# A change to a kernel

A Trainium2 kernel in raw Bass. Each change is traced through the code before it is run; then its result is given, and at the end why.

## The inputs

From the reference program:

~~~python
D_MODEL = 1024
BATCH = 1
SEQ = 512
DEPTH = 2
CHUNK = 64
NORM_EPS = 1e-6
L2_EPS = 1e-6
D_FF = 2816
MACARON_WEIGHT = 0.5
DN_HEADS = 4
DN_HEAD_DIM = 128
DN_WIDTH = DN_HEADS * DN_HEAD_DIM
CONV_K = 4
SWA_Q_HEADS = 8
SWA_KV_HEADS = 2
SWA_GROUP = SWA_Q_HEADS // SWA_KV_HEADS
SWA_HEAD_DIM = 64
SWA_Q_WIDTH = SWA_Q_HEADS * SWA_HEAD_DIM
SWA_KV_WIDTH = SWA_KV_HEADS * SWA_HEAD_DIM
SWA_WINDOW = 128
WINDOW_CHUNKS = SWA_WINDOW // CHUNK
ROPE_THETA = 10000.0
MIX_SPLIT_SIZES = (DN_WIDTH, DN_WIDTH, DN_WIDTH, DN_WIDTH, DN_HEADS, DN_HEADS,
                   SWA_Q_WIDTH, SWA_KV_WIDTH, SWA_KV_WIDTH, D_MODEL, D_MODEL)
MIX_IN_WIDTH = sum(MIX_SPLIT_SIZES)
kernel_name = "hybrid_gdn_swa_macaron_block"
_drawn_inputs = setup_inputs
def setup_inputs(seed: int = 0) -> dict:
    key = jax.random.key(seed)
    ks = jax.random.split(key, 24)
    f32 = jnp.float32
    def dense(k, fan_in, fan_out):
        return jax.random.normal(k, (DEPTH, fan_in, fan_out), f32) * fan_in ** -0.5
    def gain(k, n):
        return 1.0 + 0.02 * jax.random.normal(k, (DEPTH, n), f32)
    dt = jnp.exp(jax.random.uniform(ks[10], (DEPTH, DN_HEADS), f32, math.log(1e-3), math.log(1e-1)))
    return {
        "x": jax.random.normal(ks[0], (BATCH, SEQ, D_MODEL), f32),
        "ffn1_pre_norm": gain(ks[1], D_MODEL),
        "ffn1_w_in": dense(ks[2], D_MODEL, 2 * D_FF),
        "ffn1_w_out": dense(ks[3], D_FF, D_MODEL),
        "ffn1_post_norm": gain(ks[4], D_MODEL),
        "mix_pre_norm": gain(ks[5], D_MODEL),
        "mix_w_in": dense(ks[6], D_MODEL, MIX_IN_WIDTH),
        "dn_conv_w": jax.random.normal(ks[7], (DEPTH, CONV_K, 3 * DN_WIDTH), f32) * CONV_K ** -0.5,
        "dn_a_log": jnp.log(jax.random.uniform(ks[8], (DEPTH, DN_HEADS), f32, 1.0, 16.0)),
        "dn_dt_bias": dt + jnp.log(-jnp.expm1(-dt)),
        "dn_out_norm": gain(ks[9], DN_HEAD_DIM),
        "swa_sinks": jax.random.normal(ks[11], (DEPTH, SWA_Q_HEADS), f32),
        "w_branch_a": dense(ks[12], DN_WIDTH, D_MODEL),
        "w_branch_b": dense(ks[13], SWA_Q_WIDTH, D_MODEL),
        "mix_w_out": dense(ks[14], D_MODEL, D_MODEL),
        "mix_post_norm": gain(ks[15], D_MODEL),
        "ffn2_pre_norm": gain(ks[16], D_MODEL),
        "ffn2_w_in": dense(ks[17], D_MODEL, 2 * D_FF),
        "ffn2_w_out": dense(ks[18], D_FF, D_MODEL),
        "ffn2_post_norm": gain(ks[19], D_MODEL),
    }
def setup_inputs(seed=0):
    import zlib
    import numpy as np
    out = dict(_drawn_inputs(seed))
    spreads = {}
    factors = {'ffn1_post_norm': 2.955,
     'dn_out_norm': 8.839,
     'swa_sinks': 8.0,
     'ffn2_pre_norm': 4.145,
     'ffn2_post_norm': 16.281,
     'mix_post_norm': 3.0}
    for name, (base, spread) in spreads.items():
        noise = np.random.default_rng([zlib.crc32(name.encode()), seed]).standard_normal(out[name].shape)
        drawn = base * np.exp(spread * noise) if base else spread * noise
        out[name] = jnp.asarray(drawn.astype(out[name].dtype))
    for name, factor in factors.items():
        out[name] = (out[name] * factor).astype(out[name].dtype)
    return out
~~~

## The kernel

This version passes the check below. Parts that the changes do not touch are left out, as marked.

~~~python
import concourse.bass as bass
from concourse import mybir
from contextlib import ExitStack
DEPTH, SEQ, D, FF = 2, 512, 1024, 2816
P = 128
KT = D // P
FT = FF // P
TT = SEQ // P
CH = 64
NCH = SEQ // CH
H = 4
EPS = 1e-6
DK_SCALE = float(P) ** -0.5
SWA_SCALE = float(CH) ** -0.5
RING = 4
RAWS = 2
A_CHUNKS = KT // 2
# ... lines 18 to 28 left out
LAYER_TILES = 2 * FFN_TILES + M_TILES
# ... lines 30 to 32 left out
GROUPS = FT // 2
FIRST, FINAL = 1, GROUPS - 1
UNITS = 7
FAST = FINAL * UNITS
# ... lines 37 to 43 stand in the diff
def ends(L, n):
    return L == DEPTH - 1 and n == 2
def m_unit(j):
    return UNIT_M + (4 * j if j < 16 else 64 + 2 * (j - 16) if j < 20 else 72 + 4 * (j - 20) if j < 48 else 184 + (j - 48))
# ... lines 48 to 169 left out
    def at(self, layer, n):
        return layer * self.per + (n + self.grant)
def trunk(nc, wstream, swstream, xin, xtin, par, gpost, consts, rope, out):
# ... lines 173 to 175 left out
    with ctx:
# ... lines 177 to 179 left out
        def at(name, shape, off, dt=f32):
            return nc.alloc_sbuf_tensor_at(name, shape, dt, offset=base + int(off))
        X_AT, HHI_AT, HLO_AT = 0, 16 * kb, 60 * kb
# ... lines 183 to 185 left out
        uhi = at("uhi", [P, KT, SEQ], 104 * kb, f32r)
        ulo = at("ulo", [P, KT, SEQ], 120 * kb, f32r)
# ... lines 188 to 190 left out
        tmp = at("tmp", [P, 6, SEQ], 184 * kb)
# ... lines 192 to 204 left out
        rb = small("rb", SEQ)
# ... lines 206 to 221 left out
        S = at("S", [P, H, P], 48 * kb)
# ... lines 223 to 244 left out
        hf = at("hf", [P, FT, SEQ], HLO_AT)
        uf = at("uf", [P, KT, SEQ], 76 * kb)
# ... lines 247 to 272 left out
        def bank(b, lo=0, n=SEQ, p0=0, p1=P):
            return ps[p0:p1, b * SEQ + lo:b * SEQ + lo + n]
# ... lines 275 to 277 left out
        def sem(name, per, grant=0):
            return Signal(ctx.enter_context(nc.semaphore(name)), per, grant)
# ... lines 280 to 282 left out
        gemm_done = sem("gemm_done", LAYER_UNITS, 16)
        tile_read = sem("tile_read", LAYER_TILES, 8)
# ... lines 285 to 287 left out
        xt_in = [sem(f"xt_in{i}", 0) for i in range(KT)]
        half_in, half_hi, half_lo = sem("half_in", 0), sem("half_hi", 0), sem("half_lo", 0)
        diag_done, rb_made, rb_out = sem("diag_done", 0), sem("rb_made", 0), sem("rb_out", 0)
        silu_scaled, h_scaled = sem("silu_scaled", 0), sem("h_scaled", 0)
# ... lines 292 to 305 left out
        u_lo = sem("u_lo", 48, 16)
        m_read = sem("m_read", 38)
        ff_tanh = sem("ff_tanh", 4)
        h_hi = sem("h_hi", 2 * FT)
        h_lo = sem("h_lo", 2 * FT)
        w_in = [[sem(f"w_in{i}_{a}", 16 * FINAL) for a in range(2)] for i in range(4)]
# ... lines 312 to 318 stand in the diff
        gate1, gate2, y22_done, y21_done, h1_done, h2_done = \
            (sem(n, 2 * FINAL) for n in ("gate1", "gate2", "y22_done", "y21_done", "h1_done", "h2_done"))
        gs1_done, gs2_done, hs_done = sem("gs1_done", 0), sem("gs2_done", 0), sem("hs_done", 0)
# ... lines 322 to 417 left out
        def pc(layer, col, n=1):
# ... lines 419 to 423 left out
        def turned_at(h, k, lo=0, n=2 * P):
            return bank(4 * h + 2 * (k // 4) + k % 2, (k % 4) // 2 * 2 * P + lo, n)
        def stage_gain(st, L, k):
            return pc(L, G_PRE[st] + k)
        block = ctx.enter_context(nc.Block())
        @block.sync
        def _(sp):
            def load_xt(k):
                sp.dma_start(xT[:, k, :], xtin[k]).then_inc(xt_in[k].h, 16)
            sp.dma_start(prm[:, 0:KT], par[:, 0:KT]).then_inc(g0_in.h, 16)
# ... lines 434 to 440 left out
            sp.dma_start(prm[:, KT:], par[:, KT:]).then_inc(par_in.h, 16)
            sp.dma_start(con[:, 0:P], consts[:, 0:P]).then_inc(id_in.h, 16)
            for k in range(6, KT):
# ... lines 444 to 456 left out
            def ffn(L, f):
                c, unit = CHUNK_A[f], UNIT_A[f]
                load(L, c, c)
                for g in range(FIRST, GROUPS):
# ... lines 461 to 464 left out
                    else:
                        sp.wait_ge(*of_unit(unit_done, L, f, unit_no(g, Q_A) - LO_SLOTS))
                    load_part(L, f, g, W_11, whole(f, g, Q_A))
                    if g == 1:
                        if (L, f) == (0, 0):
                            sp.wait_ge(u_lo.h, u_lo.at(0, 0))
# ... lines 471 to 474 left out
                        sp.wait_ge(*of_group(sum3, L, f, g - 1))
                    load_part(L, f, g, W_12, r12[:, :, :])
                    if g == 1:
# ... lines 478 to 484 stand in the diff
                    load_part(L, f, g, W_22, r22[g % 2])
                    if g == 1:
                        sp.wait_ge(gemm_done.h, gemm_done.at(L, unit + 8))
                    else:
                        sp.wait_ge(*of_unit(unit_done, L, f, unit_no(g, Q_A2) - LO_SLOTS))
                    load_part(L, f, g, W_21, whole(f, g, Q_A2))
# ... lines 491 to 498 left out
            for L in range(DEPTH):
                ffn(L, 0)
                for j in range(M_CHUNKS):
                    load(L, CHUNK_M + j, CHUNK_M + j, 512 if j + 3 in HALVES else 1024)
                    if j == 12:
# ... lines 504 to 507 left out
                        for a in range(2):
                            h = slice(CH * a, CH * a + CH)
# ... lines 510 to 527 left out
        def _(pe):
# ... lines 529 to 543 left out
            def first_group(L, st, c):
                for h in range(2):
                    u0, cols = 16 * (st - 1) + 8 * h, slice(2 * P * h, 2 * P * h + 2 * P)
                    for s in range(4):
                        if h == 0:
                            pe.wait_ge(split_done.h, split_done.at(L, c + s + 1))
                        for pair in ((0, 1), (2, 3)) if s == 0 else (range(4),):
                            for i in range(2):
                                k = 2 * s + i
                                pe.wait_ge(u_lo.h, u_lo.at(L, u0 + k + 1))
                                for m in pair:
                                    if h == 0 and k == 0:
                                        pe.wait_ge(u_lo.h, u_lo.at(L, u0 + (3, 4, 7, 8)[m]))
# ... lines 557 to 564 left out
            def head_group():
                for s in range(4):
                    for i in range(2):
# ... lines 568 to 575 left out
                        pe.wait_ge(u_lo.h, u_lo.at(0, 2 * (k + 1) - 16))
# ... lines 577 to 590 left out
            def out_stage(L, n, c, kn, shi, slo, before):
                def part(k, t):
# ... lines 593 to 616 left out
                part(end[0], 3).then_inc(gemm_done.h, 1)
                for k in end[1:]:
                    last = part(k, 2)
# ... lines 620 to 622 left out
                for k in end[1:]:
                    last = part(k, 3)
# ... lines 625 to 627 left out
            def chunk(L, c, s, outs, ks, bhi, blo, k0, kn, before=None):
                pe.wait_ge(split_done.h, split_done.at(L, c + 1))
                for m, o in enumerate(outs):
                    if before is not None:
                        before(m)
                    for i, k in enumerate(ks):
                        last = mm3(o, s, i * len(outs) + m, bhi[:, k, :], blo[:, k, :], k == k0, k == kn - 1)
                    last.then_inc(gemm_done.h, 1)
            def tokens_of(u, k):
                if u in (Q_D, Q_B, Q_C, Q_C2):
                    i = {Q_D: S_3, Q_B: S_2, Q_C: S_1, Q_C2: S_4}[u]
                    return chi[i][:, k, :], clo[i][:, k, :]
                row = {Q_A: 0, Q_A2: 4, Q_D2: 4}[u] + k
                cols = slice(2 * P, 4 * P) if u == Q_D2 else slice(0, 2 * P)
                return uhi[:, row, cols], ulo[:, row, cols]
            def product(f, g, u):
                hi, lo = operand(f, g, u)
                b = role(g, {Q_A: 0, Q_D: 3, Q_B: 1, Q_A2: 0, Q_C: 2, Q_D2: 3, Q_C2: 2}[u])
                for i in range(2):
                    o = bank(b, 2 * P * i, 2 * P)
                    for k in range(4):
                        lh, ll = hi[:, k, i * P:(i + 1) * P], lo[:, k, i * P:(i + 1) * P]
                        bhi, blo = tokens_of(u, k)
                        pe.matmul(o, lh, bhi, start=u in (Q_A, Q_D) and i == 0 and k == 0, stop=False, skip_group_check=True)
                        pe.matmul(o, lh, blo, start=False, stop=False, skip_group_check=True)
                        last = pe.matmul(o, ll, bhi, start=False, stop=True, skip_group_check=True)
                return last
            def fast_group(L, f, g):
                def combined(i):
# ... lines 657 to 662 stand in the diff
                if g == 2:
                    pe.wait_ge(tile_read.h, tile_read.at(L, TILE_A[f] + 4))
                elif g > 2:
                    pe.wait_ge(*of_group(gate1, L, f, g - 2))
                product(f, g, Q_A).then_inc(unit_done.h, 1)
                pe.wait_ge(*of_unit(unit_lo, L, f, unit_no(g, Q_D)))
                combined(S_3)
                if g > 2:
                    pe.wait_ge(*of_group(y21_done, L, f, g - 2))
                product(f, g, Q_D).then_inc(unit_done.h, 1)
                pe.wait_ge(*of_unit(unit_lo, L, f, unit_no(g, Q_B)))
                combined(S_2)
                pe.wait_ge(*of_move(SEED_B, L, f, g))
                product(f, g, Q_B).then_inc(unit_done.h, 1)
                pe.wait_ge(*of_unit(unit_lo, L, f, unit_no(g, Q_A2)))
                product(f, g, Q_A2).then_inc(unit_done.h, 1)
                pe.wait_ge(*of_unit(unit_lo, L, f, unit_no(g, Q_C)))
                combined(S_1)
                pe.wait_ge(*of_move(SEED_C, L, f, g))
                product(f, g, Q_C).then_inc(unit_done.h, 1)
                pe.wait_ge(*of_unit(unit_lo, L, f, unit_no(g, Q_D2)))
                pe.wait_ge(*of_move(KEPT_D, L, f, g))
                product(f, g, Q_D2).then_inc(unit_done.h, 1)
                pe.wait_ge(*of_unit(unit_lo, L, f, unit_no(g, Q_C2)))
                combined(S_4)
                pe.wait_ge(*of_group(y22_done, L, f, g))
                product(f, g, Q_C2).then_inc(unit_done.h, 1)
# ... lines 690 to 709 left out
            def mixer(L):
# ... lines 711 to 914 left out
                for j in range(3, 48):
# ... lines 916 to 927 left out
                    elif j >= 40:
                        grp, i = (j - 40) // 2, j % 2
                        y = (ybhi, yblo) if grp < 2 else (yahi, yalo)
                        def before(m, grp=grp, i=i):
                            if i == 0 and grp == 0:
                                pe.wait_ge(m_read.h, m_read.at(L, 34 + m + 1))
                            elif i == 0:
                                pe.wait_ge(tile_read.h, tile_read.at(L, TILE_M + 4 * grp + m - 4 + 1))
# ... lines 936 to 940 left out
                def before_out(k, b):
# ... lines 942 to 945 left out
                    else:
                        pe.wait_ge(tile_read.h, tile_read.at(L, TILE_M + 12 + b + 1))
# ... lines 948 to 954 left out
        def _(act):
            def split(s, slot_free, cols=1024):
                act.wait_ge(raw_ready[s].h, slot_free[0])
                act.wait_ge(gemm_done.h, slot_free[1])
                act.activation(whi[:, s, 0:cols], raw[:, s % RAWS, 0:cols], ACT.Copy).then_inc(hi_done.h, 1)
# ... lines 960 to 990 left out
            def u_round(L, st, h):
                for k in range(KT):
                    act.wait_ge(turned.h, turned.at(L, 8 * (st - 1) + 4 * h + 3 + k // 4))
                    if k >= 2:
                        act.wait_ge(u_lo.h, u_lo.at(L, 16 * (st - 1) + 8 * h + k - 1))
                    act.activation(uhi[:, k, 2 * P * h:2 * P * h + 2 * P], turned_at(h, k), ACT.Copy, scale=stage_gain(st, L, k)) \
# ... lines 997 to 1023 left out
            def unit_round(L, f, g, u):
                n = unit_no(g, u)
                if u in (Q_A, Q_A2, Q_C2):
                    i = {Q_A: W_11, Q_A2: W_21, Q_C2: W_22}[u]
                    act.wait_ge(*of_part(i, L, f, g))
                else:
                    act.wait_ge(*of_group({Q_D: sum3, Q_B: sum22, Q_C: sum11, Q_D2: sum4}[u], L, f, g))
                if n >= HI_SLOTS:
                    act.wait_ge(*of_unit(unit_done, L, f, n - HI_SLOTS))
                elif n == 0 and (L, f) == (0, 0):
# ... lines 1034 to 1045 stand in the diff
                act.wait_ge(*of_unit(unit_done, L, f, unit_no(g, Q_A)))
                if g == 2:
                    free_of_first(L, f)
# ... lines 1049 to 1057 stand in the diff
                act.wait_ge(*of_unit(unit_done, L, f, unit_no(g, Q_B)))
                if g > 2:
                    act.wait_ge(*of_group(h1_done, L, f, g - 2))
                act.activation(bank(role(g, 2)), bank(role(g, 1)), ACT.Copy).then_inc(moved.h, 1)
                act.activation(tmp[:, 0, :], bank(role(g, 1)), ACT.Copy).then_inc(moved.h, 1)
# ... lines 1063 to 1068 stand in the diff
                else:
                    act.wait_ge(*of_unit(unit_done, L, f, unit_no(g, Q_A2)))
                    act.activation(tmp[:, 4, :], bank(role(g, 0)), ACT.Tanh, scale=0.5).then_inc(tanh_done.h, 1)
            def second_tanh(L, f, g):
                if (L, f) == (0, 0):
                    act.wait_ge(gs2_done.h, g)
                else:
                    act.wait_ge(*of_group(y21_done, L, f, g))
                if g > 1:
                    act.wait_ge(*of_group(h2_done, L, f, g - 1))
                act.activation(tmp[:, 5, :], tmp[:, 0, :], ACT.Tanh, scale=0.5).then_inc(tanh_done.h, 1)
            def first_out(L, f):
# ... lines 1081 to 1087 stand in the diff
            def h_round(L, f, k):
                free = {0: Q_D, 1: Q_B, 2: Q_C, 3: Q_C2}.get(k // 4, Q_C2)
                act.wait_ge(*of_unit(unit_done, L, f, unit_no(FINAL, free)))
                if k < 2:
                    act.wait_ge(tile_read.h, tile_read.at(L, TILE_A[f] + 4))
                else:
                    act.wait_ge(*of_group(h2_done, L, f, k // 2))
                act.activation(hhi[:, k, :], hf[:, k, :], ACT.Copy, scale=0.5).then_inc(h_hi.h, 1)
            def ffn(L, f):
                ub, last = UNIT_A[f] + 4 * A_CHUNKS, CHUNK_A[f] + A_CHUNKS
                def out_split(i):
                    c = last + i
                    if i < 4:
# ... lines 1101 to 1121 stand in the diff
                    unit_round(L, f, g, Q_D2)
                    unit_round(L, f, g, Q_C2)
                    keep_b(L, f, g)
# ... lines 1125 to 1127 left out
                    first_tanh(L, f, g)
                    if g < FINAL:
                        unit_round(L, f, g + 1, Q_A)
                        unit_round(L, f, g + 1, Q_D)
                    else:
                        out_split(0)
                        out_split(1)
                        second_tanh(L, f, g)
                        out_split(2)
                        h_round(L, f, 2)
                for i in range(3, B_CHUNKS):
                    out_split(i)
                    h_round(L, f, i)
                    if i == 13 and f == 0:
                        act.activation(bab[:, :].rearrange("p (k c) -> p k c", c=16)[:, :, 0:8], pc(L, C_BA, 64).rearrange("p (k c) -> p k c", c=8),
                                       ACT.Copy).then_inc(ba_hi.h, 1)
                boundary(L, 2 * f, CHUNK_A[f] + A_CHUNKS + B_CHUNKS, ub + B_CHUNKS - LAST)
            def mixer(L):
                def ready(step, b):
                    act.wait_ge(misc[b].h, misc[b].at(L, USE[step, b] + 1))
                def do(step):
                    k = step[0]
                    if k == "evac" and step[1] < 38:
# ... lines 1151 to 1155 left out
                        if i >= 22:
                            act.activation(gates[:, i - 22, :], bank(b), ACT.Tanh, scale=0.5).then_inc(m_read.h, 1)
                        else:
# ... lines 1159 to 1166 left out
                            act.activation(dst, chunks(bank(b)) if 12 <= i < 16 else bank(b), ACT.Copy).then_inc(m_read.h, 1)
                    elif k == "conv":
# ... lines 1169 to 1173 left out
                        act.activation(tmp[:, 4 + i % 2, :], cv[:, h, 0:SEQ], ACT.Copy, scale=pc(L, C_CONV + 4 * i)).then_inc(tap0.h, 1)
                    elif k == "silu":
                        i = step[1]
                        act.wait_ge(conv_done.h, conv_done.at(L, i + 1))
                        act.activation(tmp[:, i % 2, :], tmp[:, 4 + i % 2, :], ACT.Tanh, scale=0.5).then_inc(c_tanh.h, 1)
# ... lines 1179 to 1234 left out
                    elif k == "invp":
# ... lines 1236 to 1238 left out
                        act.activation(block_cols(Pm[:, 8 * i:8 * i + 8, :], lev, 0), half_cols(bank(b, 0, 256), lev),
                                       ACT.Copy).then_inc(misc_out[b].h, 1)
                    elif k == "zcp":
# ... lines 1242 to 1246 left out
                        act.activation(Zf[CH:P, :, CH:P], Z[CH:P, :, :], ACT.Copy).then_inc(zf_copied.h, 1)
# ... lines 1248 to 1284 left out
                    elif k == "sc":
# ... lines 1286 to 1291 left out
                        for b4 in range(4):
                            last = act.activation(pexp[n % 2][:, b4, 0:w], bank(5, b4 * P, w), ACT.Exp, bias=mneg[:, b4:b4 + 1],
                                                  scale=SWA_SCALE, accum_out=sm[:, b4:b4 + 1])
# ... lines 1295 to 1308 left out
                    elif k == "so":
                        t = step[1]
                        if t:
                            ready(step, 7)
                            for h in range(H):
                                last = act.activation(tmp[:, 2, h * P:(h + 1) * P], bank(7, h * P, P), ACT.Copy,
                                                      scale=exs[:, 4 * t + h:4 * t + h + 1])
# ... lines 1316 to 1394 left out
        def _(dve):
            dve.sem_inc(split_done.h, 4)
            dve.sem_inc(tile_read.h, 8)
# ... lines 1398 to 1408 left out
            def y_mean(L, n, t):
                w = 1.0 if n == 1 else 4.0
                dve.wait_ge(ysq_done.h, ysq_done.at(L, 4 * n + t + 1))
                dve.tensor_scalar(msy[:, t:t + 1], ssy[:, t:t + 1], w / D, w * EPS, ALU.mult, ALU.add).then_inc(msy_done.h, 1)
# ... lines 1413 to 1423 left out
            def x_add(L, n, t):
# ... lines 1425 to 1427 left out
                for half in range(2):
                    dve.wait_ge(yg_done.h, yg_done.at(L, 8 * n + 2 * t + half + 1))
                    xt = x[:, t, half * SEQ:(half + 1) * SEQ]
                    dve.scalar_tensor_tensor(xt, slot_of(t, half), ry[:, t:t + 1], xt, ALU.mult, ALU.add).then_inc(x_new.h, 1)
            def x_mean(L, st, t):
                dve.wait_ge(xsq_done.h, xsq_done.at(L, 4 * (st - 1) + t + 1))
                dve.tensor_scalar(msx[:, t:t + 1], ssx[:, t:t + 1], 1.0 / D, EPS, ALU.mult, ALU.add).then_inc(msx_done.h, 1)
            def u_rest(L, st, h):
                for k in range(KT):
                    c = slice(2 * P * h, 2 * P * h + 2 * P)
                    dve.wait_ge(u_hi.h, u_hi.at(L, 16 * (st - 1) + 8 * h + k + 1))
                    dve.scalar_tensor_tensor(ulo[:, k, c], turned_at(h, k), stage_gain(st, L, k), uhi[:, k, c].bitcast(f32), ALU.mult,
                                             ALU.subtract).then_inc(u_lo.h, 1)
# ... lines 1441 to 1470 left out
            def sum_3(L, f, g):
                dve.wait_ge(*of_part(W_12, L, f, g))
                dve.wait_ge(*of_part(W_22, L, f, g))
                if g > 1:
                    dve.wait_ge(*of_unit(unit_done, L, f, unit_no(g, Q_D) - LO_SLOTS))
                dve.tensor_tensor(whole(f, g, Q_D), r12[:, :, :], r22[g % 2], ALU.add).then_inc(sum3.h, 1)
            def sum_11(L, f, g):
                dve.wait_ge(*of_part(W_11, L, f, g))
                dve.wait_ge(*of_part(W_12, L, f, g))
                if g > 1:
                    dve.wait_ge(*of_unit(unit_done, L, f, unit_no(g, Q_C) - LO_SLOTS))
                dve.tensor_tensor(whole(f, g, Q_C), r12[:, :, :], whole(f, g, Q_A), ALU.add).then_inc(sum11.h, 1)
            def sum_22(L, f, g):
                dve.wait_ge(*of_group(sum11, L, f, g))
                dve.wait_ge(*of_part(W_22, L, f, g))
                if g > 1:
                    dve.wait_ge(*of_unit(unit_done, L, f, unit_no(g, Q_B) - LO_SLOTS))
                else:
                    dve.wait_ge(gemm_done.h, gemm_done.at(L, UNIT_A[f] + 4))
                dve.tensor_tensor(whole(f, g, Q_B), whole(f, g, Q_C), r22[g % 2], ALU.add).then_inc(sum22.h, 1)
            def sum_4(L, f, g):
                dve.wait_ge(*of_group(sum22, L, f, g))
                dve.wait_ge(*of_part(W_21, L, f, g))
                if g > 1:
                    dve.wait_ge(*of_unit(unit_done, L, f, unit_no(g, Q_D2) - LO_SLOTS))
                else:
                    dve.wait_ge(gemm_done.h, gemm_done.at(L, UNIT_A[f] + 16))
                dve.tensor_tensor(whole(f, g, Q_D2), whole(f, g, Q_B), whole(f, g, Q_A2), ALU.add).then_inc(sum4.h, 1)
            def unit_rest(L, f, g, u):
                hi, lo = operand(f, g, u)
                dve.wait_ge(*of_unit(unit_hi, L, f, unit_no(g, u)))
                if u == Q_C2:
                    if g == 1:
                        dve.wait_ge(gemm_done.h, gemm_done.at(L, UNIT_A[f] + 4))
                    else:
                        dve.wait_ge(*of_unit(unit_done, L, f, unit_no(g, u) - LO_SLOTS))
                dve.tensor_tensor(lo, whole(f, g, u), hi.bitcast(f32), ALU.subtract).then_inc(unit_lo.h, 1)
# ... lines 1508 to 1524 stand in the diff
                dve.wait_ge(c_hi.h, c_hi.at(L, 4 * f + i + 1))
                dve.tensor_tensor(clo[i][:, :, :], cf[i][:, :, :], chi[i][:, :, :].bitcast(f32), ALU.subtract).then_inc(c_lo.h, 1)
            def y22(L, f, g):
                dve.wait_ge(*of_unit(unit_done, L, f, unit_no(g, Q_C)))
                dve.wait_ge(*of_move(KEPT_D, L, f, g))
                dve.tensor_tensor(tmp[:, 1, :], bank(role(g, 2)), tmp[:, 1, :], ALU.subtract).then_inc(y22_done.h, 1)
            def y21(L, f, g):
                dve.wait_ge(*of_unit(unit_done, L, f, unit_no(g, Q_D2)))
                dve.wait_ge(*of_move(KEPT_R, L, f, g))
                dve.tensor_tensor(tmp[:, 0, :], bank(role(g, 3)), tmp[:, 0, :], ALU.subtract).then_inc(y21_done.h, 1)
                if (L, f) == (0, 0):
                    dve.wait_ge(*of_group(y21_done, L, f, g))
                    dve.tensor_tensor(wide(tmp[:, 0, :]), wide(tmp[:, 0, :]), rb_half(1), ALU.mult).then_inc(gs2_done.h, 1)
            def rb_half(i):
                return rb[:, 256 * i:256 * i + 256].rearrange("p (a c) -> p a c", a=1).to_broadcast([P, 2, 256])
            def scaled_a(L, f, g):
                dve.wait_ge(*of_unit(unit_done, L, f, unit_no(g, Q_A2)))
                dve.tensor_tensor(wide(tmp[:, 2, :]), wide(bank(role(g, 0))), rb_half(0), ALU.mult).then_inc(gs1_done.h, 1)
            def first_gate(L, f, g):
                dve.wait_ge(*of_tanh(1, L, f, g))
                source = tmp[:, 2, :] if (L, f) == (0, 0) else bank(role(g, 0))
                dve.scalar_tensor_tensor(tmp[:, 4, :], tmp[:, 4, :], 1.0, source, ALU.add, ALU.mult).then_inc(gate1.h, 1)
            def h_half(g, i):
                return hf[:, 2 * g:2 * g + 2, 256 * i:256 * i + 256]
            def first_h(L, f, g):
                dve.wait_ge(*of_unit(unit_done, L, f, unit_no(g, Q_C2)))
                dve.wait_ge(*of_group(gate1, L, f, g))
                if (L, f) == (0, 0):
                    dve.tensor_tensor(wide(tmp[:, 4, :]), wide(tmp[:, 4, :]), wide(bank(role(g, 2))), ALU.mult).then_inc(hs_done.h, 1)
                    dve.wait_ge(hs_done.h, 2 * g - 1)
                    dve.tensor_tensor(h_half(g, 0), wide(tmp[:, 4, :]), rb_half(0), ALU.mult).then_inc(h1_done.h, 1)
                else:
                    dve.tensor_tensor(h_half(g, 0), wide(tmp[:, 4, :]), wide(bank(role(g, 2))), ALU.mult).then_inc(h1_done.h, 1)
            def second_h(L, f, g):
                dve.wait_ge(*of_tanh(2, L, f, g))
                dve.scalar_tensor_tensor(tmp[:, 5, :], tmp[:, 5, :], 1.0, tmp[:, 0, :], ALU.add, ALU.mult).then_inc(gate2.h, 1)
                dve.wait_ge(*of_group(gate2, L, f, g))
                if (L, f) == (0, 0):
                    dve.tensor_tensor(tmp[:, 5, :], tmp[:, 5, :], tmp[:, 1, :], ALU.mult).then_inc(hs_done.h, 1)
                    dve.wait_ge(hs_done.h, 2 * g)
                    dve.tensor_tensor(h_half(g, 1), wide(tmp[:, 5, :]), rb_half(1), ALU.mult).then_inc(h2_done.h, 1)
                else:
                    dve.tensor_tensor(h_half(g, 1), wide(tmp[:, 5, :]), wide(tmp[:, 1, :]), ALU.mult).then_inc(h2_done.h, 1)
            def first_out(L, f):
                if (L, f) == (0, 0):
# ... lines 1570 to 1592 stand in the diff
                   .then_inc(h_lo.h, 1)
            def ffn(L, f):
                last = CHUNK_A[f] + A_CHUNKS
# ... lines 1596 to 1621 stand in the diff
                    if g < FINAL:
                        sum_3(L, f, g + 1)
                        sum_11(L, f, g + 1)
# ... lines 1625 to 1627 left out
                    if (L, f) == (0, 0):
                        scaled_a(L, f, g)
                    first_gate(L, f, g)
                    y22(L, f, g)
                    if g < FINAL:
                        sum_22(L, f, g + 1)
                        unit_rest(L, f, g + 1, Q_A)
                    else:
                        split(L, last, last % RING)
                    y21(L, f, g)
                    if g < FINAL:
                        unit_rest(L, f, g + 1, Q_D)
                        sum_4(L, f, g + 1)
                    else:
                        split(L, last + 1, (last + 1) % RING)
                        first_h(L, f, g)
                        second_h(L, f, g)
# ... lines 1645 to 1655 left out
            def mixer(L):
# ... lines 1657 to 1662 left out
                def do(step):
# ... lines 1664 to 1670 left out
                    elif k == "gprep":
# ... lines 1672 to 1674 left out
                        dve.tensor_tensor(gb_t[:, :].rearrange("p (t c) -> p t c", c=4), bav[:, :, 4:8], dt, ALU.add).then_inc(g_dve.h, 1)
# ... lines 1676 to 1679 left out
                        dve.tensor_scalar(beta[:, :], beta[:, :], 0.5, 0.5, ALU.mult, ALU.add).then_inc(g_dve.h, 1)
# ... lines 1681 to 1688 left out
                    elif k == "evac" and step[1] >= 38:
# ... lines 1690 to 1692 left out
                        if i < 46:
# ... lines 1694 to 1697 left out
                            dve.scalar_tensor_tensor(m1[i // 4][:, i % 4, :], gates[:, 8 + i, :], 1.0, bank(b), ALU.add, ALU.mult) \
                               .then_inc(tile_read.h, 1)
                        else:
# ... lines 1701 to 1703 left out
                            dve.scalar_tensor_tensor(tmp[:, i % 4, :], gates[:, i, :], 1.0, bank(b), ALU.add, ALU.mult).then_inc(tile_read.h, 1)
                            if i % 4 == 3:
                                for q in range(i - 3, i + 1):
                                    dve.wait_ge(tile_read.h, tile_read.at(L, TILE_M + 8 + q + 1))
                                    dve.tensor_tensor(tmp[:, q % 4, :], tmp[:, q % 4, :], m1[q // 4][:, q % 4, :], ALU.add).then_inc(mg_done.h, 1)
# ... lines 1709 to 1732 left out
                    elif k == "lq":
                        dve.wait_ge(ssq_done.h, ssq_done.at(L, 4))
                        dve.tensor_scalar(eqs[:, :], ssq[:, :], P * EPS, 4 * P * EPS * EPS, ALU.mult, ALU.add).then_inc(eq_done.h, 1)
                        dve.wait_ge(eq_done.h, eq_done.at(L, 1))
                    elif k == "knorm":
                        dve.wait_ge(ssk_done.h, ssk_done.at(L, 4))
                        dve.tensor_scalar(msk[:, :], ssk[:, :], 0.25, EPS, ALU.mult, ALU.add).then_inc(msk_done.h, 1)
# ... lines 1740 to 1794 left out
                    elif k == "invd":
# ... lines 1796 to 1804 left out
                        for odd, v, b in zip((1, 0), (Z, Zt), bs):
                            p1 = CH if v is Zt and lev == TOP else P
                            part = block_cols(v[0:p1, s8, :], lev, odd)
# ... lines 1808 to 1821 left out
                    elif k == "rope":
# ... lines 1823 to 1832 left out
                        if i < 4:
                            dve.tensor_tensor(attn_in(i), chunks(swapped_at(i)), chunks(tmp[:, i % 2, :]), ALU.add).then_inc(roped.h, 1)
                        else:
                            dve.tensor_tensor(tmp[:, 0, :], swapped_at(i), tmp[:, 0, :], ALU.add).then_inc(k_roped.h, 1)
                    elif k == "sc":
# ... lines 1838 to 1843 left out
                        dve.tensor_tensor(mneg[:, 4:8], pc(L, C_SINK, 4), mneg[:, 0:4], ALU.add).then_inc(sc_max.h, 1)
# ... lines 1845 to 1888 left out
                    elif k == "on":
                        t = step[1]
                        dve.wait_ge(sso_done.h, sso_done.at(L, t + 1))
                        dve.scalar_tensor_tensor(mo[:, 4 * t:4 * t + 4], sso[:, 4 * t:4 * t + 4], 1.0 / P, eqs[:, 4 * t:4 * t + 4],
                                                 ALU.mult, ALU.add).then_inc(mo_done.h, 1)
# ... lines 1894 to 1903 left out
                    elif k == "zsilu":
                        i = step[1]
                        dve.wait_ge(z_tanh.h, z_tanh.at(L, i + 1))
                        dve.scalar_tensor_tensor(z[:, i, :], tmp[:, i % 2, :], 1.0, z[:, i, :], ALU.add, ALU.mult).then_inc(z_done.h, 1)
# ... lines 1908 to 1926 left out
            def head_rest(k):
                dve.wait_ge(u_hi.h, u_hi.at(0, 2 * (k + 1) - 16))
                dve.scalar_tensor_tensor(ulo[:, k, :], xT[:, k, :], stage_gain(0, 0, k), uhi[:, k, :].bitcast(f32), ALU.mult,
                                         ALU.subtract).then_inc(u_lo.h, 2)
# ... lines 1931 to 1939 left out
                head_rest(k)
            split(0, 2, 2)
            for k in range(6, KT):
# ... lines 1943 to 1951 stand in the diff
                linked[0] = 0
                ffn(L, 0)
                mixer(L)
# ... lines 1955 to 1957 left out
        def _(pool):
# ... lines 1959 to 1981 left out
            def mixer(L):
                def level_mask(i, lev):
                    s8 = slice(8 * i, 8 * i + 8)
                    pool.tensor_tensor(Cs[:, s8, :], NN[:, s8, 0:CH], many(con[:, K_LEV + 64 * (lev - LEVELS[0]):][:, 0:64], 8),
                                       ALU.mult).then_inc(c_done.h, 1)
                def do(step):
# ... lines 1988 to 2008 left out
                    elif k == "invp":
                        i, lev = step[1], step[2]
                        s8 = slice(8 * i, 8 * i + 8)
# ... lines 2012 to 2023 left out
                pool.wait_ge(u_lo.h, u_lo.at(L, 16))
# ... lines 2025 to 2028 left out
                for j in range(M_CHUNKS):
# ... lines 2030 to 2037 left out
                    if j == 47:
                        pool.wait_ge(mg_done.h, mg_done.at(L, 8))
                        pool.wait_ge(gemm_done.h, gemm_done.at(L, m_unit(44)))
                        pool.wait_ge(x_out.h, x_out.at(L, 16))
                        pool.wait_ge(x_out2.h, x_out2.at(L, 16))
                        pool.sem_inc(pool_begun.h, 1)
# ... lines 2044 to 2074 stand in the diff
ACT_LINKS = 2
POOL_LINKS = 1
def constants():
# ... lines 2078 to 2094 left out
    for n, lev in enumerate(LEVELS):
# ... lines 2096 to 2181 left out
~~~

## The check

Each version is built for the chip and then run in the instruction-level simulator with its race detector on. The run must end, and the outputs must be finite and agree with the reference within bounds. A version can fail by a data race, a semaphore race, a deadlock, NaN or inf, wrong values, a read of memory that it has not written, or a refusal by the build. The simulator fills memory that was never written with NaN and refuses most reads of bytes that still belong to an earlier tile. The race detector takes semaphore waits and drains, with what follows from them, as order. Queue order serves between TensorE's matmuls and transposes, except in the row-tile case below; on another engine it does not order a compute instruction's write after an earlier compute instruction's read, whatever the distance. It also counts as data races, when nothing orders them, two engines on one PSUM bank and 32-partition quadrant, reads included; two matmuls from different row tiles of one tiling mode into one bank and quadrant; and two Pool instructions in which different Q7 cores both read or both write the same 16 partitions, the cores being counted from each operand's start partition. A wait on an engine's compute instruction covers its earlier compute instructions. Most reads of SBUF or PSUM bytes last written under another tensor's name are refused, padding included.

## Change 1, to the kernel above

~~~diff
--- before.py
+++ after.py
@@ -37,7 +37,8 @@
 LO_SLOTS, HI_SLOTS = 8, 5
 Q_A, Q_D, Q_B, Q_A2, Q_C, Q_D2, Q_C2 = range(UNITS)
 W_11, W_12, W_22, W_21 = range(4)
-S_3, S_2, S_4, S_1 = range(4)
+S_3, S_2, S_1, S_4 = range(4)
+MADE = (1, 2, 4, 3)
 SEED_B, KEPT_D, SEED_C, KEPT_R = range(4)
 def unit_no(g, u):
     return UNITS * (g - 1) + u
@@ -312,7 +313,7 @@
         sum11, sum22 = sem("sum11", 2 * FINAL), sem("sum22", 2 * FINAL)
         sum3, sum4 = sem("sum3", 2 * FINAL), sem("sum4", 2 * FINAL)
         unit_hi, unit_lo, unit_done = sem("unit_hi", 2 * FAST), sem("unit_lo", 2 * FAST), sem("unit_done", 2 * FAST)
-        u_whole = sem("u_whole", 8)
+        u_whole, u_sum = sem("u_whole", 4), sem("u_sum", 4)
         c_sum, c_hi, c_lo = sem("c_sum", 8), sem("c_hi", 8), sem("c_lo", 8)
         moved = sem("moved", 8 * FINAL)
         tanh_done = sem("tanh_done", 4 * FINAL)
@@ -478,7 +479,8 @@
                         sp.wait_ge(gemm_done.h, gemm_done.at(L, unit))
                     elif g == 2:
                         sp.wait_ge(gemm_done.h, gemm_done.at(L, unit + 16))
-                        sp.wait_ge(u_whole.h, u_whole.at(L, 4 * f + 2))
+                        if (L, f) == (0, 0):
+                            sp.wait_ge(u_whole.h, u_whole.at(0, 1))
                     else:
                         sp.wait_ge(*of_unit(unit_lo, L, f, unit_no(g - 2, Q_C2)))
                         sp.wait_ge(*of_group(sum22, L, f, g - 2))
@@ -657,6 +659,7 @@
                     if g == 1:
                         pe.wait_ge(c_lo.h, c_lo.at(L, 4 * f + i + 1))
                 if g == 1:
+                    pe.wait_ge(u_whole.h, u_whole.at(L, 2 * f + 2))
                     for i in (1, 2):
                         pe.matmul(bank(role(g, i)), uhi[:, 4, 0:P], uhi[:, 4, :], start=True, stop=True, skip_group_check=True)
                 pe.wait_ge(*of_unit(unit_lo, L, f, unit_no(g, Q_A)))
@@ -1034,12 +1037,17 @@
                     act.wait_ge(u_lo.h, u_lo.at(0, 0))
                 else:
                     act.wait_ge(gemm_done.h, gemm_done.at(L, UNIT_A[f] + (0, 12, 12, 16, 16)[n]))
-                    if n == 4:
-                        act.wait_ge(u_whole.h, u_whole.at(L, 4 * f + 2))
+                    if n == 4 and (L, f) == (0, 0):
+                        act.wait_ge(u_whole.h, u_whole.at(0, 1))
                 act.activation(operand(f, g, u)[0], whole(f, g, u), ACT.Copy).then_inc(unit_hi.h, 1)
             def combined_round(L, f, i):
-                act.wait_ge(c_sum.h, c_sum.at(L, 4 * f + i + 1))
+                act.wait_ge(c_sum.h, c_sum.at(L, 4 * f + MADE[i]))
                 act.activation(chi[i][:, :, :], cf[i][:, :, :], ACT.Copy).then_inc(c_hi.h, 1)
+            def second_half_whole(L, f):
+                for k in range(KT):
+                    last = act.activation(uf[:, k, 256:512], turned_at(1, k), ACT.Copy, scale=stage_gain(2 * f, L, k))
+                    if k % 4 == 3:
+                        last.then_inc(u_whole.h, 1)
             def free_of_first(L, f):
                 act.wait_ge(tile_read.h, tile_read.at(L, TILE_A[f] + 4))
             def keep_a(L, f, g):
@@ -1049,9 +1057,7 @@
                 act.activation(bank(role(g, 1)), bank(role(g, 0)), ACT.Copy, scale=-1.0).then_inc(moved.h, 1)
             def keep_d(L, f, g):
                 act.wait_ge(*of_unit(unit_done, L, f, unit_no(g, Q_D)))
-                if g == 1:
-                    free_of_first(L, f)
-                else:
+                if g > 1:
                     act.wait_ge(*of_group(h2_done, L, f, g - 1))
                 act.activation(tmp[:, 1, :], bank(role(g, 3)), ACT.Copy).then_inc(moved.h, 1)
             def keep_b(L, f, g):
@@ -1063,6 +1069,8 @@
             def first_tanh(L, f, g):
                 if g > 1:
                     act.wait_ge(*of_group(h1_done, L, f, g - 1))
+                else:
+                    free_of_first(L, f)
                 if (L, f) == (0, 0):
                     act.wait_ge(gs1_done.h, g)
                     act.activation(tmp[:, 4, :], tmp[:, 2, :], ACT.Tanh, scale=0.5).then_inc(tanh_done.h, 1)
@@ -1081,7 +1089,7 @@
                 for i in range(2):
                     if (L, f) == (0, 0):
                         act.wait_ge(tile_read.h, tile_read.at(0, i + 1))
-                        act.activation(tmp[:, 4 + i, :], tmp[:, i, :], ACT.Tanh, scale=0.5).then_inc(ff_tanh.h, 1)
+                        act.activation(tmp[:, 4 + i, :], tmp[:, 2 + i, :], ACT.Tanh, scale=0.5).then_inc(ff_tanh.h, 1)
                     else:
                         act.wait_ge(gemm_done.h, gemm_done.at(L, UNIT_A[f] + 12 + 2 * i + 1))
                         act.activation(tmp[:, 4 + i, :], bank(2 * i), ACT.Tanh, scale=0.5).then_inc(ff_tanh.h, 1)
@@ -1101,21 +1109,32 @@
                         act.wait_ge(*of_unit(unit_done, L, f, unit_no(FINAL, (Q_A2, Q_C, Q_C, Q_C2)[i])))
                     split(c % RING, (turn(L, 16 * (c // RING + 1)), gemm_done.at(L, ub + max(i - 3, 0))))
                 unit_round(L, f, 1, Q_A)
+                if (L, f) != (0, 0):
+                    second_half_whole(L, f)
                 combined_round(L, f, S_3)
-                combined_round(L, f, S_2)
                 if (L, f) == (0, 0):
                     act.wait_ge(rb_made.h, 1)
                     act.activation(rb[:, :], bank(4), ACT.Copy).then_inc(rb_out.h, 1)
                 unit_round(L, f, 1, Q_D)
-                for g in range(FIRST, GROUPS):
-                    if g > 1:
-                        second_tanh(L, f, g - 1)
+                combined_round(L, f, S_2)
+                unit_round(L, f, 1, Q_B)
+                unit_round(L, f, 1, Q_A2)
+                keep_a(L, f, 1)
+                first_out(L, f)
+                combined_round(L, f, S_1)
+                unit_round(L, f, 1, Q_C)
+                keep_d(L, f, 1)
+                keep_b(L, f, 1)
+                unit_round(L, f, 1, Q_D2)
+                combined_round(L, f, S_4)
+                unit_round(L, f, 1, Q_C2)
+                unit_round(L, f, 2, Q_A)
+                first_tanh(L, f, 1)
+                unit_round(L, f, 2, Q_D)
+                for g in range(2, GROUPS):
+                    second_tanh(L, f, g - 1)
                     unit_round(L, f, g, Q_B)
                     unit_round(L, f, g, Q_A2)
-                    if g == 1:
-                        combined_round(L, f, S_4)
-                        combined_round(L, f, S_1)
-                        first_out(L, f)
                     keep_a(L, f, g)
                     unit_round(L, f, g, Q_C)
                     keep_d(L, f, g)
@@ -1508,17 +1527,26 @@
             def part_of_u(i):
                 row, col = (0, 4, 0, 4)[i], (0, 0, 256, 256)[i]
                 return uf[:, row:row + 4, col:col + 256]
+            def whole_part(L, f, i):
+                part = slice(4 * (i % 2), 4 * (i % 2) + 4), slice(256 * (i // 2), 256 * (i // 2) + 256)
+                dve.wait_ge(u_lo.h, u_lo.at(L, 16 * (2 * f - 1) + 16))
+                dve.tensor_tensor(uf[:, part[0], part[1]], uhi[:, part[0], part[1]].bitcast(f32), ulo[:, part[0], part[1]].bitcast(f32),
+                                  ALU.add).then_inc((u_whole if i // 2 else u_sum).h, 1)
             def combine(L, f, i):
-                dve.wait_ge(u_whole.h, u_whole.at(L, 4 * f + (2, 3, 4, 3)[i]))
                 if i == S_3:
+                    dve.wait_ge(u_whole.h, u_whole.at(L, 2 * f + 1))
+                    dve.wait_ge(u_sum.h, u_sum.at(L, 2 * f + 1))
                     ins = dve.tensor_tensor(cf[S_3][:, :, :], part_of_u(0), part_of_u(2), ALU.subtract)
                 elif i == S_2:
-                    dve.wait_ge(c_sum.h, c_sum.at(L, 4 * f + S_3 + 1))
+                    dve.wait_ge(c_sum.h, c_sum.at(L, 4 * f + MADE[S_3]))
+                    dve.wait_ge(u_whole.h, u_whole.at(L, 2 * f + 2))
                     ins = dve.tensor_tensor(cf[S_2][:, :, :], cf[S_3][:, :, :], part_of_u(3), ALU.add)
                 elif i == S_1:
+                    dve.wait_ge(u_whole.h, u_whole.at(L, 2 * f + 2))
                     ins = dve.tensor_tensor(cf[S_1][:, :, :], part_of_u(2), part_of_u(3), ALU.subtract)
                 else:
-                    dve.wait_ge(c_sum.h, c_sum.at(L, 4 * f + S_2 + 1))
+                    dve.wait_ge(c_sum.h, c_sum.at(L, 4 * f + MADE[S_2]))
+                    dve.wait_ge(u_sum.h, u_sum.at(L, 2 * f + 2))
                     ins = dve.tensor_tensor(cf[S_4][:, :, :], part_of_u(1), cf[S_2][:, :, :], ALU.subtract)
                 ins.then_inc(c_sum.h, 1)
             def combined_rest(L, f, i):
@@ -1570,23 +1598,23 @@
                     dve.wait_ge(rb_out.h, 1)
                     for i in range(2):
                         dve.wait_ge(gemm_done.h, gemm_done.at(0, 12 + 2 * i + 1))
-                        dve.tensor_tensor(tmp[:, i, :], bank(2 * i), rb[:, :], ALU.mult).then_inc(tile_read.h, 1)
+                        dve.tensor_tensor(tmp[:, 2 + i, :], bank(2 * i), rb[:, :], ALU.mult).then_inc(tile_read.h, 1)
                     for i in range(2):
                         dve.wait_ge(ff_tanh.h, ff_tanh.at(0, i + 1))
-                        dve.scalar_tensor_tensor(tmp[:, i, :], tmp[:, 4 + i, :], 1.0, tmp[:, i, :], ALU.add, ALU.mult).then_inc(silu_scaled.h, 1)
+                        dve.scalar_tensor_tensor(tmp[:, 4 + i, :], tmp[:, 4 + i, :], 1.0, tmp[:, 2 + i, :], ALU.add, ALU.mult).then_inc(silu_scaled.h, 1)
                         dve.wait_ge(silu_scaled.h, i + 1)
                         dve.wait_ge(gemm_done.h, gemm_done.at(0, 12 + 2 * i + 2))
-                        dve.tensor_tensor(tmp[:, 2 + i, :], tmp[:, i, :], bank(2 * i + 1), ALU.mult).then_inc(h_scaled.h, 1)
+                        dve.tensor_tensor(tmp[:, 4 + i, :], tmp[:, 4 + i, :], bank(2 * i + 1), ALU.mult).then_inc(h_scaled.h, 1)
                     for i in range(2):
                         dve.wait_ge(h_scaled.h, i + 1)
-                        dve.tensor_tensor(hf[:, i, :], tmp[:, 2 + i, :], rb[:, :], ALU.mult).then_inc(tile_read.h, 1)
+                        dve.tensor_tensor(hf[:, i, :], tmp[:, 4 + i, :], rb[:, :], ALU.mult).then_inc(tile_read.h, 1)
                     return
                 for i in range(2):
                     dve.wait_ge(ff_tanh.h, ff_tanh.at(L, 2 * f + i + 1))
-                    dve.scalar_tensor_tensor(tmp[:, i, :], tmp[:, 4 + i, :], 1.0, bank(2 * i), ALU.add, ALU.mult).then_inc(tile_read.h, 1)
+                    dve.scalar_tensor_tensor(tmp[:, 4 + i, :], tmp[:, 4 + i, :], 1.0, bank(2 * i), ALU.add, ALU.mult).then_inc(tile_read.h, 1)
                     dve.wait_ge(gemm_done.h, gemm_done.at(L, UNIT_A[f] + 12 + 2 * i + 2))
                     dve.wait_ge(tile_read.h, tile_read.at(L, TILE_A[f] + 2 * i + 1))
-                    dve.tensor_tensor(hf[:, i, :], tmp[:, i, :], bank(2 * i + 1), ALU.mult).then_inc(tile_read.h, 1)
+                    dve.tensor_tensor(hf[:, i, :], tmp[:, 4 + i, :], bank(2 * i + 1), ALU.mult).then_inc(tile_read.h, 1)
             def h_rest(L, f, k):
                 dve.wait_ge(h_hi.h, h_hi.at(L, f * FT + k + 1))
                 dve.scalar_tensor_tensor(hlo[:, k, :], hf[:, k, :], 0.5, hhi[:, k, :].bitcast(f32), ALU.mult, ALU.subtract) \
@@ -1596,26 +1624,43 @@
                 sum_11(L, f, 1)
                 unit_rest(L, f, 1, Q_A)
                 sum_3(L, f, 1)
+                if (L, f) != (0, 0):
+                    whole_part(L, f, 0)
                 combine(L, f, S_3)
                 sum_22(L, f, 1)
                 combine(L, f, S_2)
                 combined_rest(L, f, S_3)
+                unit_rest(L, f, 1, Q_D)
+                if (L, f) != (0, 0):
+                    whole_part(L, f, 1)
                 combine(L, f, S_4)
+                unit_rest(L, f, 1, Q_B)
                 combined_rest(L, f, S_2)
+                unit_rest(L, f, 1, Q_A2)
                 combine(L, f, S_1)
-                unit_rest(L, f, 1, Q_D)
                 sum_4(L, f, 1)
-                for g in range(FIRST, GROUPS):
-                    if g > 1:
-                        first_h(L, f, g - 1)
+                combined_rest(L, f, S_1)
+                unit_rest(L, f, 1, Q_C)
+                unit_rest(L, f, 1, Q_D2)
+                combined_rest(L, f, S_4)
+                unit_rest(L, f, 1, Q_C2)
+                y22(L, f, 1)
+                first_out(L, f)
+                sum_11(L, f, 2)
+                unit_rest(L, f, 2, Q_A)
+                sum_3(L, f, 2)
+                if (L, f) == (0, 0):
+                    scaled_a(L, f, 1)
+                first_gate(L, f, 1)
+                y21(L, f, 1)
+                unit_rest(L, f, 2, Q_D)
+                sum_22(L, f, 2)
+                sum_4(L, f, 2)
+                for g in range(2, GROUPS):
+                    first_h(L, f, g - 1)
                     unit_rest(L, f, g, Q_B)
                     unit_rest(L, f, g, Q_A2)
-                    if g > 1:
-                        second_h(L, f, g - 1)
-                    else:
-                        combined_rest(L, f, S_4)
-                        combined_rest(L, f, S_1)
-                        first_out(L, f)
+                    second_h(L, f, g - 1)
                     unit_rest(L, f, g, Q_C)
                     unit_rest(L, f, g, Q_D2)
                     unit_rest(L, f, g, Q_C2)
@@ -1943,9 +1988,13 @@
                 head_rest(k)
             x_mean(0, 0, 0)
             x_mean(0, 0, 1)
+            whole_part(0, 0, 0)
+            whole_part(0, 0, 2)
             split(0, 3, 3)
             x_mean(0, 0, 2)
             x_mean(0, 0, 3)
+            whole_part(0, 0, 3)
+            whole_part(0, 0, 1)
             dve.wait_ge(par_in.h, 16)
             dve.wait_ge(con_in.h, 16)
             for L in range(DEPTH):
@@ -2044,31 +2093,18 @@
                         pool.dma_start(x[:, :, :], x_home).then_inc(x_back.h, 16)
                         pool.wait_ge(misc_out[4].h, misc_out[4].at(L, USE[("otr", TT - 1), 4] + 1))
                         load_gain(L, 1)
-            def whole_u(L, f):
-                st = 2 * f
-                for i, (row, col) in enumerate(((0, 0), (0, 256), (4, 256), (4, 0))):
-                    if i == 0:
-                        pool.wait_ge(u_lo.h, u_lo.at(L, 16 * (st - 1) + 8))
-                    elif i == 1:
-                        pool.wait_ge(u_lo.h, u_lo.at(L, 16 * (st - 1) + 16))
-                    part = slice(row, row + 4), slice(col, col + 256)
-                    pool.tensor_tensor(uf[:, part[0], part[1]], uhi[:, part[0], part[1]].bitcast(f32), ulo[:, part[0], part[1]].bitcast(f32),
-                                       ALU.add).then_inc(u_whole.h, 1)
             pool.wait_ge(x_in[TT - 1].h, 16)
             load_gain(0, 0)
             for t in range(TT):
                 x_power(0, 0, t)
-            whole_u(0, 0)
             for L in range(DEPTH):
                 boundary(L, 0)
                 mixer(L)
                 boundary(L, 1)
-                whole_u(L, 1)
                 pool.wait_ge(yg_done.h, yg_done.at(L, 16))
                 load_gain(L, 2)
                 boundary(L, 2)
                 if L < DEPTH - 1:
-                    whole_u(L + 1, 0)
                     pool.wait_ge(yg_done.h, yg_done.at(L, 24))
                     load_gain(L + 1, 0)
 DVE_LINKS = 100
~~~

### Trace

1. The hunks in order:
- Constants: `S_1` and `S_4` swap indices (now 2 and 3). `MADE = (1, 2, 4, 3)` is new.
- Semaphores: `u_whole` becomes 4 per layer, and `u_sum`, 4 per layer, is added.
- SP: the `u_whole` wait before the g = 2 `W_22` load stays only for (0, 0), at count 1.
- PE: `fast_group` at g = 1 waits for `u_whole.at(L, 2 * f + 2)` before its two opening matmuls.
- ACT rounds: the hi-slot wait for n == 4 is narrowed, `combined_round` uses `MADE`, and `second_half_whole` copies `turned_at(1, k)` (banks 4 to 7) to `uf`.
- ACT keeps: `free_of_first` moves from `keep_d` to `first_tanh` for g = 1.
- ACT `first_out`: it reads `tmp[:, 2 + i, :]`.
- ACT `ffn`: group 1 is written out, with `first_out` after `keep_a(L, f, 1)`.
- DVE: `whole_part` is new, and `combine` has new waits.
- DVE `first_out`: `tmp` rows 2 to 5 replace rows 0 to 5.
- DVE `ffn`: group 1 is written out, with `first_out` after `y22(L, f, 1)`.
- DVE head: four `whole_part` calls are added.
- Pool: `whole_u` is removed.

2. Do the quarters of `uf` agree? `whole_part` with i = 0, 1, 2, 3 takes rows 0, 4, 0, 4 and columns 0, 0, 256, 256. `part_of_u` uses `(0, 4, 0, 4)[i], (0, 0, 256, 256)[i]`, which is the same. The head calls 0, 2, 3, 1 give `u_sum` 1, `u_whole` 1, `u_whole` 2, `u_sum` 2. Their wait is `u_lo.at(0, 0)` = 16, and eight `head_rest` calls at 2 each supply 16. Both `uhi` and `ulo` are therefore written first. This closes.

3. Do the later counts of `u_whole` and `u_sum` agree? At (0, 1) `second_half_whole` increments at k = 3 and k = 7, giving `u_whole` 3 and 4. The waits are `at(0, 3)` and `at(0, 4)`. `u_sum` gains one from part 0 and one from part 1, again 3 and 4. Layer 1 adds 4 to each. The counts close.

4. Does `MADE` match the making order? DVE calls `combine` for `S_3`, `S_2`, `S_4`, `S_1`, so `c_sum` reaches 1, 2, 3, 4 in that order. `MADE[S_3]` = 1, `MADE[S_2]` = 2, `MADE[S_1]` = `MADE[2]` = 4, `MADE[S_4]` = `MADE[3]` = 3. This matches. ACT rounds run `S_3`, `S_2`, `S_1`, `S_4`, so `c_hi` 1, 2, 3, 4 match `c_hi.at(L, 4 * f + i + 1)`. DVE `combined_rest` has the same order, so `c_lo` matches PE. The addresses of `cf`, `chi` and `clo` are left out.

5. PE's added wait at (0, 0) needs `u_whole` 2. The head's part 3 supplies it before DVE enters `ffn`, so PE passes. The old ACT waits for n == 4 and the SP wait need `u_whole` 1, which part 2 supplies.

6. Does the unit order hold in group 1? ACT runs `Q_A`, `Q_D`, `Q_B`, `Q_A2`, `Q_C`, `Q_D2`, `Q_C2`, then `Q_A` and `Q_D` of g = 2. DVE `unit_rest` has the same order, so `unit_hi` and `unit_lo` map to the right units. The `moved` increments come as `keep_a`, `keep_d`, `keep_b`, that is 0, 1, 2, 3. This closes as counting.

7. Do the two `first_out` routines still meet at (0, 0)? ACT's queue reads:
`keep_a(L, f, 1)`, `first_out(L, f)`, `combined_round(L, f, S_1)`, `unit_round(L, f, 1, Q_C)`.
Inside `first_out` at (0, 0), ACT executes `act.wait_ge(tile_read.h, tile_read.at(0, i + 1))`. With grant 8 and i = 0 the target is 9.

8. Who takes `tile_read` from 8 to 9? The start is `dve.sem_inc(tile_read.h, 8)`. The next printed increment is in DVE's own `first_out`: `dve.tensor_tensor(tmp[:, 2 + i, :], bank(2 * i), rb[:, :], ALU.mult).then_inc(tile_read.h, 1)`. The other printed ones are later in that same routine or in the mixer's `evac`, which follows `ffn(0, 0)`. The four increments of `first_out` fit the waits `tile_read.at(L, TILE_A[f] + 4)`.

9. Where does DVE reach that increment? Its new list for group 1 is `combine(S_1)`, `sum_4`, `combined_rest(L, f, S_1)`, `unit_rest` for `Q_C` and `Q_D2`, `combined_rest(S_4)`, `unit_rest(Q_C2)`, `y22`, and only then `first_out(L, f)`. The Trainium skill, on the PSUM page, states that ScalarE and VectorE queues are strict FIFO, so DVE cannot pass a blocked instruction to get there.

10. What does `combined_rest(0, 0, S_1)` need? It executes `dve.wait_ge(c_hi.h, c_hi.at(L, 4 * f + i + 1))` with i = 2, target 3. ACT has issued only `combined_round` for `S_3` and `S_2` before its `first_out`, so `c_hi` stands at 2. The third increment comes from `combined_round(L, f, S_1)`, behind the blocked ACT wait. The cycle is: ACT waits for `tile_read` 9 from DVE, and DVE waits for `c_hi` 3 from ACT. `tile_read` stays at 8.

11. Can another engine break it? `c_hi` is raised only by ACT in the printed lines. PE raises neither: it finishes `Q_A`, `Q_D`, `Q_B` and `Q_A2` at most, then stops in `combined(S_1)` on `c_lo` 3. In the earlier order DVE called `first_out` after `combined_rest(S_4)` and `combined_rest(S_1)`, and ACT ran both `combined_round` calls before its own `first_out`, so no cycle existed. For (L, f) other than (0, 0), ACT waits on `gemm_done` instead and no such loop arises. Only the first trip is affected, and it is always taken.

12. Is something else met before this? The new `tmp` use at (0, 0) is never reached by DVE. `keep_a` moves banks only and touches no `tmp` row. In later stages `second_half_whole` reads banks 6 and 7, which DVE's `u_rest` also reads for k = 6 and 7. `u_round` at k = 7 waits only for six `u_lo` steps of that half. Whether something later in `boundary` orders the last two is in left-out lines. That place comes after `ffn(0, 0)` and is not reached.

13. Weighing: the head, the first sums, `S_3`, `S_2` and the first four units run with their counts satisfied. Then ACT stands at `tile_read` 9 and DVE at `c_hi` 3, on every schedule, in layer 0, first feed-forward. The bank question of step 12 is only possible, and later. The hidden placement of the swapped `cf`, `chi` and `clo` gives no printed fault. The forecast is a hang.

Verdict before the run: it deadlocks (chance of passing: 3 in 100).

### Result

The version failed with a data race.

~~~text
RaceCondition: Single-core race (core 0)
READ(lof02_128) without proper synchronization with prior op WRITE(lor02_144) which is DVE instruction #31, but this READ is only synchronized with DVE instructions through #27.
Prior Instruction I-20114 : DVE TensorTensor wait:S[unit_hi]>=3 out=[dt.float32r@lor02_144_set:[[1024, 128], [1, 1024]]] in=[dt.float32@lof02_128_set:[[1024, 128], [1, 1024]], dt.float32@hir02_160_set:[[1024, 128], [1, 1024]]] op=AluOpType.subtract  update:S[unit_lo]++1
Current Instruction I-20124 : DVE TensorTensor wait:S[gemm_done]>=32 out=[dt.float32@lof05_131_set:[[1024, 128], [1, 1024]]] in=[dt.float32@lof02_128_set:[[1024, 128], [1, 1024]], dt.float32@lof03_129_set:[[1024, 128], [1, 1024]]] op=AluOpType.add  update:S[sum4]++1
~~~

## Trying a fix

The later write, lor02, is DVE's `unit_rest` of `Q_B` (unit 2, hence `unit_hi` 3), which puts the low part over `lof02`, its own input. The later read is `sum_4`: `gemm_done` 32 is grant 16 plus 16, and it adds lof02 and lof03. The new group 1 list calls `unit_rest` for `Q_B` and `Q_A2` before `sum_4`, so `sum_4` would add low parts, and even a wait would leave it wrong. It must run before both, as it does for g + 1 in the loop. The other sums keep that order. Separately, steps 7 to 10 hold: ACT's `first_out` blocks `c_hi` 3. Moving it behind `Q_C2` lets DVE reach its own. Step 12's bank 6 and 7 reads also get a `u_lo` wait, since the printed order stops at six steps.

~~~diff
--- before.py
+++ after.py
@@ -1045,4 +1045,5 @@
                 act.activation(chi[i][:, :, :], cf[i][:, :, :], ACT.Copy).then_inc(c_hi.h, 1)
             def second_half_whole(L, f):
+                act.wait_ge(u_lo.h, u_lo.at(L, 16 * (2 * f - 1) + 16))
                 for k in range(KT):
                     last = act.activation(uf[:, k, 256:512], turned_at(1, k), ACT.Copy, scale=stage_gain(2 * f, L, k))
@@ -1121,5 +1122,4 @@
                 unit_round(L, f, 1, Q_A2)
                 keep_a(L, f, 1)
-                first_out(L, f)
                 combined_round(L, f, S_1)
                 unit_round(L, f, 1, Q_C)
@@ -1129,4 +1129,5 @@
                 combined_round(L, f, S_4)
                 unit_round(L, f, 1, Q_C2)
+                first_out(L, f)
                 unit_round(L, f, 2, Q_A)
                 first_tanh(L, f, 1)
@@ -1635,9 +1636,9 @@
                     whole_part(L, f, 1)
                 combine(L, f, S_4)
+                sum_4(L, f, 1)
                 unit_rest(L, f, 1, Q_B)
                 combined_rest(L, f, S_2)
                 unit_rest(L, f, 1, Q_A2)
                 combine(L, f, S_1)
-                sum_4(L, f, 1)
                 combined_rest(L, f, S_1)
                 unit_rest(L, f, 1, Q_C)
~~~

`sum_4` now reads both whole quarters before `unit_rest` replaces them; its waits need only loads, `sum22` and the first group's matmuls. ACT raises `c_hi` to 4 and `unit_hi` to 7 before its `first_out`, so DVE reaches `tile_read` 9. The counts stay the same. The `u_lo` wait depends only on DVE work before `ffn`. The remaining risk is a hidden overlap of `cf`, `chi`, `uf` or a bank in left-out lines, which keeps the chance moderate. Chance of passing: 62 in 100.

The patched version passed the check.

The run of the patched order reported no race or hang; it was not run on a chip. The patch cures the fault: `sum_4` reads whole values again. ACT's `first_out` moves in every stage, though only (0, 0) had the cycle, so later stages give up its earlier place. The `u_lo` wait holds even k = 0 for all of `u_rest`. No run tested that wait or the `first_out` move alone. The text before the patch calls the write of lor02 the later one; in the message it is the prior instruction, and the read by `sum_4` comes after it. The printed lines show no wait that orders the write by `unit_rest` of `Q_B` after the read by `sum_4` that now stands before it.

## Why change 1 failed

The rule is in the code: where `unit_rest` writes its low part over its own source, as for `Q_B` and `Q_A2`, every sum that takes the whole must come before it. In the kernel before the change, `sum_4(L, f, 1)` stood ahead of the loop with the group 1 splits of `Q_B` and `Q_A2`. On a chip, VectorE is a strict FIFO by the Trainium skill's PSUM page, so `sum_4` would follow both overwrites and form a wrong fourth sum; that was not run.

The trace in hindsight. Step 6 stopped short. It closed "as counting": it matched `unit_hi` and `unit_lo` with the units but did not ask which bytes `unit_rest` destroys. Step 9 listed `sum_4` without noting what now stood before it. The old list and the two operands of `sum_4` would have shown it.

Step 12 asked "Is something else met before this?" and named nothing earlier, which was wrong: the race comes first. Step 11 misplaced PE: after `Q_A2` it waits for `unit_lo` of `Q_C` before it calls `combined(S_1)`, and DVE's `unit_rest` for `Q_C` follows the blocked `combined_rest` of `S_1`. PE would therefore stop on `unit_lo`, not on `c_lo` 3. Step 13 took satisfied counts as sufficient, and its forecast of a hang as the result was wrong.

The cycle of steps 7 to 10 follows from the printed code but lies later, since `sum_4` stands before `combined_rest(L, f, S_1)`. The hang itself was not run. The patched version removes it in the same patch as the race, so no run shows it apart. Step 12's bank suspicion was likewise not run alone; whether left-out lines already ordered those reads is open.

To carry over. When a change reorders hand-written instruction lists in which a split overwrites its source in place, check that every reader of the whole value, such as `sum_4`, still precedes the split of each operand. Matching semaphore counts does not show this.
